# A change to a kernel

A Trainium2 kernel in Tile for eight cores. Each change is traced through the code before it is run; then its result is given, and at the end why.

## The inputs

From the reference program:

~~~python
D_MODEL = 1024
BATCH = 1
SEQ = 1024
DEPTH = 1
GRID_W = 64
CTX_LEN = 256
RET_HEADS = 8
RET_DK = 64
RET_DV = 64
RET_W = RET_HEADS * RET_DK
RET_VW = RET_HEADS * RET_DV
RET_CHUNK = 128
NA_HEADS = 8
NA_DH = 64
NA_W = NA_HEADS * NA_DH
NA_WIN_H = 8
NA_WIN_W = 16
D_FF = 4 * D_MODEL
ROPE_BASE = 10000.0
EPS = 1e-6
NEG_INF = -1e30
IN_COLS = 2 * RET_W + 2 * RET_VW + 3 * NA_W + 2 * D_MODEL
SPLIT_AT = (RET_W, 2 * RET_W, 2 * RET_W + RET_VW, 2 * RET_W + 2 * RET_VW,
            2 * RET_W + 2 * RET_VW + NA_W, 2 * RET_W + 2 * RET_VW + 2 * NA_W,
            2 * RET_W + 2 * RET_VW + 3 * NA_W)
kernel_name = 'hybrid_retention_natten_dit_block'
_drawn_inputs = setup_float32
def setup_float32(seed: int = 0) -> dict:
    key = jax.random.key(0)
    ks = jax.random.split(key, 18)
    def nrm(k, shape, s):
        return jax.random.normal(k, shape, jnp.float32) * s
    base_logit = jnp.asarray(np.log(2.0 ** (5 + np.arange(RET_HEADS)) - 1.0), jnp.float32)
    return {
        'x': nrm(ks[0], (BATCH, SEQ, D_MODEL), 1.0),
        'c': nrm(ks[1], (BATCH, D_MODEL), 1.0),
        'ctx': nrm(ks[2], (BATCH, CTX_LEN, D_MODEL), 1.0),
        'c_ctx': nrm(ks[3], (D_MODEL,), 1.0),
        'w_ada': nrm(ks[4], (DEPTH, D_MODEL, 6 * D_MODEL), 0.5 * D_MODEL ** -0.5),
        'b_ada': nrm(ks[5], (DEPTH, 6 * D_MODEL), 0.02),
        'norm_pre_mix': 1.0 + nrm(ks[6], (DEPTH, D_MODEL), 0.02),
        'norm_post_mix': 1.0 + nrm(ks[7], (DEPTH, D_MODEL), 0.02),
        'norm_pre_ffn': 1.0 + nrm(ks[8], (DEPTH, D_MODEL), 0.02),
        'norm_post_ffn': 1.0 + nrm(ks[9], (DEPTH, D_MODEL), 0.02),
        'w_in': nrm(ks[10], (DEPTH, D_MODEL, IN_COLS), D_MODEL ** -0.5),
        'ret_decay_logit': base_logit[None, None, :] + nrm(ks[11], (DEPTH, 2, RET_HEADS), 0.05),
        'w_ret_out': nrm(ks[12], (DEPTH, RET_VW, D_MODEL), RET_VW ** -0.5),
        'na_rpb': nrm(ks[13], (DEPTH, NA_HEADS, 2 * NA_WIN_H - 1, 2 * NA_WIN_W - 1), 0.02),
        'w_na_out': nrm(ks[14], (DEPTH, NA_W, D_MODEL), NA_W ** -0.5),
        'w_o': nrm(ks[15], (DEPTH, D_MODEL, D_MODEL), D_MODEL ** -0.5),
        'w_ff1': nrm(ks[16], (DEPTH, D_MODEL, D_FF), D_MODEL ** -0.5),
        'w_ff2': nrm(ks[17], (DEPTH, D_FF, D_MODEL), D_FF ** -0.5),
    }
def setup_float32(seed=0):
    import zlib
    import numpy as np
    out = dict(_drawn_inputs(seed))
    spreads = {}
    factors = {'norm_pre_mix': 4.958,
     'norm_post_mix': 22.74,
     'norm_pre_ffn': 30.889,
     'norm_post_ffn': 32.518,
     'na_rpb': 30.199}
    for name, (base, spread) in spreads.items():
        noise = np.random.default_rng([zlib.crc32(name.encode()), seed]).standard_normal(out[name].shape)
        drawn = base * np.exp(spread * noise) if base else spread * noise
        out[name] = __import__('jax').numpy.asarray(drawn.astype(out[name].dtype))
    for name, factor in factors.items():
        out[name] = (out[name] * factor).astype(out[name].dtype)
    return out
def setup_inputs():
    return {k: jnp.asarray(v).astype(jnp.bfloat16) for k, v in setup_float32(0).items()}
~~~

## The kernel

This version passes the check below. Parts that the changes do not touch are left out, as marked.

~~~python
import numpy as np
import ml_dtypes
import concourse.bass as bass
from concourse import mybir
BF = mybir.dt.bfloat16
F32 = mybir.dt.float32
ACTF = mybir.ActivationFunctionType
ALU = mybir.AluOpType
AX = mybir.AxisListType
GROUPS = [list(range(8))]
# ... lines 11 to 16 stand in the diff
    "w1_0": 0,
    "w1_1": 8192,
    "fin": 16384,
    "w1_2": 16384,
    "w1_3": 24576,
    "wf": 24576,
    "wc": 31744,
    "w1_4": 32768,
    "wgf": 36864,
# ... lines 26 to 33 left out
    "osq": 51200,
    "qq": 51200,
    "on": 53248,
    "R": 54272,
    "Rb": 56320,
    "ckw": 57344,
# ... lines 40 to 47 left out
    "qst": 65536,
    "x1": 67584,
    "kst": 67584,
    "x2": 69632,
    "tk": 16384,
# ... lines 53 to 55 left out
    "qk": 74752,
    "x5": 75776,
    "kw": 77824,
# ... lines 59 to 61 left out
    "qfb": 81920,
# ... lines 63 to 67 left out
    "gs": 86016,
# ... lines 69 to 71 left out
    "xT": 98304,
    "w2_11": 106496,
    "w2_12": 114688,
    "w7": 114688,
    "wg": 122880,
    "w2_13": 122880,
    "xcT": 126976,
# ... lines 79 to 99 left out
def _tables():
    idx = np.arange(P)
    tok = np.arange(1024)
    inv = 10000.0 ** (-np.arange(0, 32, 2, dtype=np.float32) / 32.0)
    row = (tok // 64).astype(np.float32)
    col = (tok % 64).astype(np.float32)
    ang = np.concatenate([row[:, None] * inv, col[:, None] * inv], axis=-1)
# ... lines 107 to 114 stand in the diff
    jr = np.stack([127 - idx, idx], 1).astype(np.float32)
    cr = np.stack([255 - idx, idx, 127 - idx, idx + 128], 1).astype(np.float32)
    c = idx % 64
    kc = np.arange(64)
    c0 = np.clip(c - 8, 0, 48)
# ... lines 120 to 130 stand in the diff
    x = ins["x"][0]
    w_in = ins["w_in"][0].rearrange("(k p) f -> p k f", p=P)
    w_in4 = w_in[:, :, 0:3584].rearrange("p k (s h) -> p k s h", h=512)
    w_ada = ins["w_ada"][0].rearrange("(k p) f -> p k f", p=P)
    out = outs[0][0]
    pid = nc.sync.partition_id()
# ... lines 137 to 140 left out
    with (
# ... lines 142 to 144 left out
        tc.sbuf_pool(name="work", bufs=2) as wk,
        tc.psum_pool(name="psum", bufs=2) as pp,
    ):
        def T(name, shape, dt):
            return mp.tile(shape, dt, name=name, offset=OFF[name])
        def big():
            return pp.tile([P, 1024], F32, name="big", tag="big")
        def mm():
            return pp.tile([P, 512], F32, name="mm", tag="mm")
        def tp():
            return pp.tile([P, 8, P], BF, name="tp", tag="tp")
        def flat(ap):
            return ap.rearrange("p a b -> p (a b)")
        cb = p.tile([P, cb_np.shape[1]], BF, name="cb")
        cf = p.tile([P, cf_np.shape[1]], F32, name="cf")
        identt = p.tile([P, P], BF, name="ident")
# ... lines 161 to 167 stand in the diff
        m2 = p.tile([P, 8, 4], F32, name="m2")
        G = p.tile([P, 8, 256], BF, name="G")
        yT = p.tile([P, 8, P], BF, name="yT")
        cc_cm = tc.collective(replica_groups=GROUPS, shared_outs=[ag1[:], m2[:], G[:], yT[:]], sems=4)
        cc = cc_cm.__enter__()
        def send(i, dst, src, **kw):
            return cc.remote_dma_broadcast_einops(dst, src, remote_sem=cc.sems[i], **kw)
        def recv(i, inc, dst):
            return cc.wait_inc(cc.sems[i], inc, acquire=[dst])
# ... lines 177 to 184 left out
        lg = p.tile([P, 2], BF, name="lg")
        nc.scalar.dma_start(out=lg[:], in_=ins["ret_decay_logit"].rearrange("a b c -> a (b c)").partition_broadcast(P).rearrange("p a b -> p (a b)"))
        rp = T("rp", [16, P], BF)
        ones = p.tile([P, P], BF, name="ones")
        nc.gpsimd.memset(ones[:], 1.0)
        nc.gpsimd.memset(rp[:], 0.0)
        neghalf = p.tile([P, 8], F32, name="neghalf")
        nc.gpsimd.memset(neghalf[:], -0.5)
        nc.scalar.dma_start(out=rp[1:16, 48:79], in_=ins["na_rpb"][0, 0])
        xt = []
        def loadx(i):
            t = T(f"x{i}" if i < 8 else f"c{i - 8}", [P, 1024], BF)
            nc.sync.dma_start(out=t[:], in_=x[i * P:(i + 1) * P, :] if i < 8 else ins["ctx"][0][(i - 8) * P:(i - 7) * P, :])
            xt.append(t)
        w7 = T("w7", [P, 8, 7, 64], BF)
        def loadw(slot, s):
            return nc.sync.dma_start(out=w7[:, :, slot, :], in_=w_in4[:, :, s, bass.ds(pid * 64, 64)])
# ... lines 202 to 205 left out
        nc.scalar.activation(out=warm[:], in_=ones[:, 0:1], func=ACTF.Tanh)
        pv = tp()
        nc.tensor.transpose(pv[:, 0, 0:40], v1[:], ident[0:40, 0:40])
        vc = p.tile([P, 40], F32, name="vc")
        nc.vector.tensor_copy(vc[:], pv[:, 0, 0:40])
        th = p.tile([P, 16], F32, name="th")
        nc.scalar.activation(out=th[:], in_=vc[:, 0:16], func=ACTF.Tanh, scale=0.5)
        nc.vector.tensor_scalar(out=th[:], in0=th[:], scalar1=0.5, scalar2=0.5, op0=ALU.mult, op1=ALU.add)
        sil = p.tile([P, 16], F32, name="sil")
        nc.vector.tensor_tensor(out=sil[:], in0=th[:], in1=vc[:, 0:16], op=ALU.mult)
        sl = p.tile([P, 4, 8], BF, name="sl")
# ... lines 217 to 222 stand in the diff
                nc.tensor.matmul(pa[:, 4 * j:4 * j + 4], lhsT=wada1[:, k, j * P:(j + 1) * P], rhs=sl[:, :, k], start=(k == 0), stop=(k == 7))
        pas = p.tile([P, 8], F32, name="pas")
        nc.vector.tensor_copy(pas[:], pa[:, 0:8])
        pav = pas[:].rearrange("p (j l) -> p j l", l=4)
        am = p.tile([P, 2, 2], F32, name="am")
# ... lines 228 to 233 stand in the diff
            loadx(i)
        loadw(0, 4)
        loadw(1, 5)
# ... lines 237 to 242 stand in the diff
        nc.sync.dma_start(out=wg[:], in_=w_in[:, :, bass.ds(pid * 256 + 3584, 256)])
        v2 = T("v2", [28, P], BF)
        nc.sync.dma_start(out=v2[24:28, :], in_=ins["b_ada"][0][bass.ds(pid * 512 + 2048, 512)].rearrange("(k p) -> k p", p=P))
        for j, nm in enumerate(("norm_post_mix", "norm_pre_ffn", "norm_post_ffn")):
            nc.sync.dma_start(out=v2[8 * j:8 * j + 8, :], in_=ins[nm][0].rearrange("(k p) -> k p", p=P))
        wada2 = T("wada2", [P, 8, 512], BF)
# ... lines 249 to 259 left out
        def paced(dma):
            if len(pace) > 1:
                after(dma, pace[-2])
            pace.append(dma)
# ... lines 264 to 283 left out
        xT = T("xT", [P, 8, 1024], BF)
        xcT = T("xcT", [P, 8, 256], BF)
        tk = T("tk", [P, 8, 5, 64], BF)
        wf = T("wf", [P, 8, 7, 64], BF)
        wc = T("wc", [P, 8, 5, 64], BF)
        wgf = T("wgf", [P, 8, 256], BF)
        bb = p.tile([P, 320], BF, name="bb")
        def xprep(i):
            pt = tp()
            for b in range(8):
                nc.tensor.transpose(pt[:, b, :], xt[i][:, b * P:(b + 1) * P], ident)
            nc.vector.tensor_copy(xT[:, :, i * P:(i + 1) * P] if i < 8 else xcT[:, :, (i - 8) * P:(i - 7) * P], pt[:])
            sq = wk.tile([P, 1024], BF, name="sq", tag="sq")
            nc.scalar.activation(out=sq[:], in_=xt[i][:], func=ACTF.Square, scale=1.0 / 32, accum_out=ssx[:, i:i + 1])
            nc.gpsimd.tensor_scalar(out=rsx[:, i:i + 1], in0=ssx[:, i:i + 1], scalar1=1e-6, scalar2=None, op0=ALU.add)
            nc.gpsimd.tensor_tensor(out=rsx[:, i:i + 1], in0=rsx[:, i:i + 1], in1=neghalf[:, 0:1], op=ALU.pow)
        def tokproj(t):
            ps = mm()
# ... lines 302 to 307 stand in the diff
        nc.vector.tensor_tensor(out=m1[:].rearrange("p l g -> p g l"), in0=ag1[:].rearrange("p r (j l) -> p (r j) l", l=2),
                                in1=vc[:, 24:40].unsqueeze(2).to_broadcast([P, 16, 2]), op=ALU.add)
        nc.vector.scalar_tensor_tensor(out=amul[:], in0=m1[:, :, 8:16], scalar=1.0, in1=vc[:, 16:24].unsqueeze(1).to_broadcast([P, 2, 8]), op0=ALU.add, op1=ALU.mult)
        nc.vector.tensor_copy(shb[:], m1[:, :, 0:8])
        for k in range(8):
            nc.vector.tensor_scalar(out=wf[:, k, 2:7, :], in0=w7[:, k, 2:7, :], scalar1=amul[:, 0, k:k + 1], scalar2=None, op0=ALU.mult)
        pb = mm()
        for k in range(8):
            nc.tensor.matmul(pb[:, 0:320], lhsT=shb[:, 0, k:k + 1].to_broadcast([P, P]), rhs=flat(w7[:, k, 2:7, :]), start=(k == 0), stop=(k == 7))
        xprep(0)
# ... lines 318 to 345 stand in the diff
        bt = p.tile([P, 2], F32, name="bt")
        nc.vector.tensor_copy(bt[:], pbt[:, 0:2])
        bq = p.tile([64, 1], F32, name="bq")
        nc.vector.tensor_scalar(out=bq[:], in0=bt[0:64, 0:1], scalar1=-0.125, scalar2=None, op0=ALU.mult)
        pbc = mm()
        for k in range(8):
            nc.tensor.matmul(pbc[:, 0:192], lhsT=shb[:, 1, k:k + 1].to_broadcast([P, P]), rhs=flat(w7[:, k, 2:5, :]), start=(k == 0), stop=(k == 7))
        bbc = p.tile([P, 192], BF, name="bbc")
        nc.scalar.copy(out=bbc[:], in_=pbc[:, 0:192])
        rhl = p.tile([P, 2, 10], BF, name="rhl")
        nc.vector.tensor_copy(rhl[:, 0, :], rsx[:])
        nc.vector.tensor_tensor(out=rhl[:, 1, :], in0=rsx[:], in1=rhl[:, 0, :], op=ALU.subtract)
        prs = tp()
# ... lines 359 to 438 stand in the diff
        bbg = p.tile([P, 256], BF, name="bbg")
        nc.scalar.copy(out=bbg[:], in_=pbg[:, 0:256])
        nb = T("nb", [P, 15, 64], BF)
        nc.vector.scalar_tensor_tensor(out=nb[:], in0=rt[:], scalar=-1.0, in1=cm.unsqueeze(1).to_broadcast([P, 15, 64]), op0=ALU.mult, op1=ALU.add)
        nbias = {}
        def edge_table(t, e0):
            te = T(f"nbe{t}", [P, 12, 64], BF)
            nc.gpsimd.tensor_copy(te[:, 0:8, :], nb[:, e0:e0 + 8, :])
            nc.gpsimd.memset(te[:, 8:12, :], 0.0)
            nbias[t] = te
        edge_table(0, 7)
        edge_table(1, 5)
# ... lines 451 to 458 left out
        pv2 = tp()
        nc.tensor.transpose(pv2[:, 0, 0:28], v2[:], ident[0:28, 0:28])
        gv = p.tile([P, 28], F32, name="gv")
        nc.vector.tensor_copy(gv[:], pv2[:, 0, 0:28])
        pa2 = mm()
# ... lines 464 to 468 left out
        nc.vector.tensor_tensor(out=am2[:], in0=pa2v[:, :, 0], in1=gv[:, 24:28], op=ALU.add)
        nc.vector.tensor_tensor(out=am2[:], in0=am2[:], in1=pa2v[:, :, 1], op=ALU.add)
        nM = send(1, m2[:], am2[:], repeat="R p c -> S p R c")
        loadw2(1, 2)
        loadw2(1, 3)
        ycat = T("ycat", [P, 8, P], BF)
        gs = T("gs", [P, 8, 256], BF)
        def gates(t):
# ... lines 477 to 483 stand in the diff
        def na_scores(t):
            edge = t in (0, 1, 6, 7)
            k0 = P * (0 if t < 2 else (4 if t >= 6 else t - 2))
            nl = 512 if edge else 640
            w = nl + 256
            q_ = qst[:, t * P:(t + 1) * P]
            S = big()
            nc.tensor.matmul(S[:, 0:512], lhsT=q_, rhs=kst[:, k0:k0 + 512], start=True, stop=True)
            if not edge:
                nc.tensor.matmul(S[:, 512:640], lhsT=q_, rhs=kst[:, k0 + 512:k0 + 640], start=True, stop=True)
            nc.tensor.matmul(S[:, nl:w], lhsT=q_, rhs=kcst[:], start=True, stop=True)
            sb = wk.tile([P, 896], F32, name="sb", tag="sb")
            mn = wk.tile([P, 1], F32, name="mn", tag="mn")
            nc.vector.tensor_tensor_reduce(out=sb[:, 0:w], in0=S[:, 0:w], in1=flat(nbias[t][:])[:, 0:w],
                                           scale=1.0, scalar=3e38, op0=ALU.add, op1=ALU.min, accum_out=mn[:])
            pr = wk.tile([P, 896], BF, name="pr", tag="pr")
            sm = wk.tile([P, 1], F32, name="sm", tag="sm")
            nc.scalar.activation(out=pr[:, 0:w], in_=sb[:, 0:w], func=ACTF.Exp, scale=-1.0, bias=mn[:, 0:1], accum_out=sm[:])
            nap[t] = (pr, sm, w // P, k0 // P)
        def na_transpose(t):
            pr, sm, nblk, base = nap[t]
            pt = tp()
            for j in range(nblk):
                nc.tensor.transpose(pt[:, j, :], pr[:, j * P:(j + 1) * P], ident)
            prT = wk.tile([P, 7, P], BF, name="prT", tag="prT")
            if t % 2 == 0:
                nc.vector.tensor_copy(prT[:, 0:nblk, :], pt[:, 0:nblk, :])
            else:
                nc.scalar.copy(out=prT[:, 0:nblk, :], in_=pt[:, 0:nblk, :])
            nap[t] += (prT,)
        def na_values(t):
            pr, sm, nblk, base, prT = nap[t]
            rc = wk.tile([P, 1], F32, name="rc", tag="rc")
            nc.vector.reciprocal(out=rc[:], in_=sm[:])
            on_ = mm()
            for j in range(nblk):
# ... lines 520 to 545 stand in the diff
        R = T("R", [P, 8, 64], F32)
        nc.vector.tensor_copy(R[0:64, 0, :], pst[0:64, 0:64])
        nc.vector.tensor_copy(R[64:128, 7, :], pst[64:128, 0:64])
# ... lines 549 to 569 stand in the diff
            nc.tensor.matmul(po[:, c * 64:(c + 1) * 64], lhsT=qfb[:, c, :], rhs=Rb[:, c, :], start=False, stop=True)
        osq = T("osq", [P, 8, 64], F32)
        nc.scalar.activation(out=osq[:], in_=po[:].rearrange("p (c e) -> p c e", e=64), func=ACTF.Square, scale=0.25)
        on = T("on", [P, 8, 64], BF)
# ... lines 574 to 629 stand in the diff
        yps = big()
# ... lines 631 to 637 stand in the diff
                nc.tensor.matmul(pN2[:, 0:256], lhsT=yT[64:128, h, :], rhs=wm[64:128, h, s], start=(h == 0), stop=(h == 7))
            ma = wk.tile([P, 256], BF, name="ma", tag="pr")
            nc.vector.scalar_tensor_tensor(out=ma[:], in0=Gf[:, s], scalar=1.0, in1=pR[:, 0:256], op0=ALU.add, op1=ALU.mult)
# ... lines 641 to 651 stand in the diff
                    nc.tensor.matmul(yps[:, s], lhsT=mT[:, k, :], rhs=wo[:, k, s], start=(k == 0), stop=(k == 7))
        def tp2():
# ... lines 654 to 665 stand in the diff
            nc.gpsimd.tensor_scalar(out=v[:], in0=ss[:, 0:1], scalar1=ss[:, 1:2], scalar2=1e-6, op0=ALU.add, op1=ALU.add)
            nc.gpsimd.tensor_tensor(out=o[:], in0=v[:], in1=neghalf[:, 0:1], op=ALU.pow)
        def square(src, s, acc):
            sq2 = wk.tile([P, 512], BF, name="sq2", tag="sw")
            nc.scalar.activation(out=sq2[:, 0:s.stop - s.start], in_=src[:, s], func=ACTF.Square, scale=1.0 / 32, accum_out=acc)
        H = [slice(0, 512), slice(512, 1024)]
# ... lines 672 to 676 left out
        for n in range(2):
            square(yps, H[n], ssy[:, n:n + 1])
            nc.vector.tensor_tensor(out=zt[:, H[n]], in0=yps[:, H[n]], in1=GT[0][:, H[n]], op=ALU.mult)
        rstd(rsy, ssy, "y")
        for n in range(2):
            nc.vector.scalar_tensor_tensor(out=x1[:, H[n]], in0=zt[:, H[n]], scalar=rsy[:, 0:1], in1=xown[:, H[n]], op0=ALU.mult, op1=ALU.add)
# ... lines 683 to 685 left out
        nc.vector.tensor_scalar(out=dz[:], in0=ident, scalar1=rsz[:, 0:1], scalar2=None, op0=ALU.mult)
        h2T = T("h2T", [P, 8, P], BF)
        pz = big()
        for b in range(8):
            nc.tensor.matmul(pz[:, b * P:(b + 1) * P], lhsT=x1[:, b * P:(b + 1) * P], rhs=dz[:], start=True, stop=True)
        for b in range(8):
            s = slice(b * P, (b + 1) * P)
            if b % 2 == 0:
                nc.vector.tensor_scalar(out=h2T[:, b, :], in0=pz[:, s], scalar1=amul2[:, b:b + 1], scalar2=m2f[:, 8 + b:9 + b], op0=ALU.mult, op1=ALU.add)
            else:
                nc.scalar.activation(out=h2T[:, b, :], in_=pz[:, s], func=ACTF.Identity, scale=amul2[:, b:b + 1], bias=m2f[:, 8 + b:9 + b])
        hid = []
        for q in range(8):
            ps = mm()
            for j in range(4):
                for k in range(8):
                    nc.tensor.matmul(ps[:, j * P:(j + 1) * P], lhsT=w1[q][:, k, j * P:(j + 1) * P], rhs=h2T[:, k, :], start=(k == 0), stop=(k == 7))
            r = wk.tile([P, 512], BF, name="r", tag="pr")
            nc.scalar.activation(out=r[:], in_=ps[:], func=ACTF.Relu)
            h_ = T(f"hid{q}", [P, 4, P], BF)
            nc.vector.tensor_tensor(out=flat(h_[:]), in0=r[:], in1=r[:], op=ALU.mult)
            hid.append(h_)
# ... lines 708 to 710 left out
        for i, s in enumerate((slice(0, 512), slice(512, 768), slice(768, 1024))):
            y2 = mm()
# ... lines 713 to 717 left out
            square(y2, slice(0, w), ss2[:, i:i + 1])
            nc.vector.tensor_tensor(out=zt[:, s], in0=y2[:, 0:w], in1=GT[1][:, s], op=ALU.mult)
            if i == 1:
                nc.gpsimd.tensor_tensor(out=ss2[:, 0:1], in0=ss2[:, 0:1], in1=ss2[:, 1:2], op=ALU.add)
        rstd(rs2, ss2[:, 0:3:2], "f")
        every = T("every", [P, 8, 1024], BF)
        with tc.collective(replica_groups=GROUPS, shared_outs=[every[:]], sems=1) as cc:
            for n in range(2):
                nc.vector.scalar_tensor_tensor(out=fin[:, H[n]], in0=zt[:, H[n]], scalar=rs2[:, 0:1], in1=x1[:, H[n]], op0=ALU.mult, op1=ALU.add)
            n_ = cc.remote_dma_broadcast_einops(every[:], fin[:], remote_sem=cc.sems[0], repeat="R p c -> S p R c")
# ... lines 728 to 730 left out
~~~

## The check

Each version is built for the chip and then run in the instruction-level simulator with its race detector on. The run must end, and the outputs must be finite and agree with the reference within bounds. A version can fail by a data race, a semaphore race, a deadlock, NaN or inf, wrong values, a read of memory that it has not written, or a refusal by the build. The simulator fills memory that was never written with NaN and refuses most reads of bytes that still belong to an earlier tile. Tile gives a tile its slot at its first write; tiles of one tag take their slots in the order in which the code first writes them, while other ready work may be reordered; a deadlock over slots is found when the kernel is built. The race detector takes semaphore waits and drains, with what follows from them, as order. Queue order serves between TensorE's matmuls and transposes, except in the row-tile case below; on another engine it does not order a compute instruction's write after an earlier compute instruction's read, whatever the distance. It also counts as data races, when nothing orders them, two engines on one PSUM bank and 32-partition quadrant, reads included; two matmuls from different row tiles of one tiling mode into one bank and quadrant; and two Pool instructions in which different Q7 cores both read or both write the same 16 partitions, the cores being counted from each operand's start partition. A wait on an engine's compute instruction covers its earlier compute instructions. Most reads of SBUF or PSUM bytes last written under another tensor's name are refused, padding included.

## Change 1, to the kernel above

~~~diff
--- before.py
+++ after.py
@@ -11,6 +11,7 @@
 P = 128
 BIG = 1e30
 OFF = {
+    "rbs": 51200,
     "ycat": 57856,
     "D": 49152,
     "every": 0,
@@ -107,8 +108,8 @@
     cos, sin = np.cos(ang), np.sin(ang)
     cosd = np.concatenate([cos, cos], -1).reshape(8, P, 64).transpose(1, 0, 2).reshape(P, 512)
     sind = np.concatenate([-sin, sin], -1).reshape(8, P, 64).transpose(1, 0, 2).reshape(P, 512)
-    mask = ((idx[:, None] % 10 == np.arange(10)[None, :]) & (idx[:, None] < 20)).astype(np.float32)
-    cb = np.concatenate([cosd, sind, mask], 1).astype(ml_dtypes.bfloat16)
+    cb = np.concatenate([cosd, sind], 1).astype(ml_dtypes.bfloat16)
+    sel = np.repeat((np.arange(20)[:, None] % 10 == np.arange(10)[None, :]), P, 1).astype(ml_dtypes.bfloat16)
     A = np.maximum(idx[None, :] - idx[:, None], 0).astype(np.float32)
     B = np.maximum(idx[:, None] - idx[None, :], 0).astype(np.float32)
     E = np.where(idx[:, None] < 64, idx[None, :] + 1, P - idx[None, :]).astype(np.float32)
@@ -120,11 +121,12 @@
     ok = (kc[None, :] >= c0[:, None]) & (kc[None, :] < c0[:, None] + 16)
     cm = np.where(ok, 0.0, BIG).astype(np.float32)
     cf = np.concatenate([A, B, E, jr, cr, cm], 1).astype(np.float32)
-    return np.eye(P).astype(ml_dtypes.bfloat16), cb, cf
+    return np.eye(P).astype(ml_dtypes.bfloat16), cb, cf, sel
 def kernel(tc, ins, outs):
     nc = tc.nc
-    id_np, cb_np, cf_np = _tables()
+    id_np, cb_np, cf_np, sel_np = _tables()
     id_d = nc.inline_tensor(id_np)
+    sel_d = nc.inline_tensor(sel_np)
     cb_d = nc.inline_tensor(cb_np)
     cf_d = nc.inline_tensor(cf_np)
     pad_d = nc.dram_tensor("rpb_pad", [16, 64, 128], BF)
@@ -161,7 +163,6 @@
         ident = identt[:]
         cosd = cb[:, 0:512].rearrange("p (t h) -> p t h", h=64)
         sind = cb[:, 512:1024].rearrange("p (t h) -> p t h", h=64)
-        mask = cb[0:20, 1024:1034]
         tA, tB, tE = cf[:, 0:128], cf[:, 128:256], cf[:, 256:384]
         jr, cr, cm = cf[:, 384:386], cf[:, 386:390], cf[:, 390:454]
         ag1 = p.tile([P, 8, 4], F32, name="ag1")
@@ -217,6 +218,14 @@
         silv = sil[:].rearrange("p (l k) -> p l k", l=2)
         nc.vector.tensor_copy(sl[:, 0:2, :], silv)
         nc.vector.tensor_tensor(out=sl[:, 2:4, :], in0=silv, in1=sl[:, 0:2, :], op=ALU.subtract)
+        lf = p.tile([P, 2], F32, name="lf")
+        ax = p.tile([P, 2], F32, name="ax")
+        u = p.tile([P, 2], F32, name="u")
+        nc.scalar.activation(out=ax[:], in_=lg[:], func=ACTF.Abs)
+        nc.scalar.activation(out=u[:], in_=ax[:], func=ACTF.Exp, scale=-1.0)
+        nc.vector.tensor_scalar(out=u[:], in0=u[:], scalar1=1.0, scalar2=None, op0=ALU.add)
+        nc.scalar.activation(out=ax[:], in_=u[:], func=ACTF.Ln)
+        nc.vector.tensor_scalar(out=lf[:], in0=lg[:], scalar1=0.0, scalar2=None, op0=ALU.min)
         pa = mm()
         for j in range(2):
             for k in range(8):
@@ -228,6 +237,18 @@
         am_ = nc.vector.tensor_tensor(out=am[:], in0=pav[:, :, 0:2], in1=pav[:, :, 2:4], op=ALU.add)
         n_ = send(0, ag1[:], flat(am[:]), repeat="R p c -> S p R c")
         recv(0, n_, ag1[:])
+        lv = p.tile([P, 1], F32, name="lv")
+        ln8 = p.tile([P, 1], F32, name="ln8")
+        tmp = p.tile([P, P], F32, name="mtmp")
+        dmask = p.tile([P, P], BF, name="dmask")
+        qdec = p.tile([P, P], BF, name="qdec")
+        g128 = p.tile([P, 1], F32, name="g128")
+        kd = p.tile([P, 6], F32, name="kd")
+        kde = p.tile([P, 6], F32, name="kde")
+        nc.vector.memset(ln8[:], float(-np.log(8.0)))
+        nc.vector.tensor_tensor(out=lf[:], in0=lf[:], in1=ax[:], op=ALU.subtract)
+        nc.vector.tensor_copy(lv[0:64, :], lf[0:64, 0:1])
+        nc.vector.tensor_copy(lv[64:128, :], lf[64:128, 1:2])
         after(loadw(5, 0), am_)
         loadw(6, 3)
         for i in range(4):
@@ -237,6 +258,8 @@
         nc.sync.dma_start(out=cb[:], in_=cb_d[:])
         for i in range(4, 10):
             loadx(i)
+        sel = T("D", [20, 10, P], BF)
+        nc.sync.dma_start(out=flat(sel[:]), in_=sel_d[:])
         nc.sync.dma_start(out=cf[:], in_=cf_d[:])
         nc.sync.dma_start(out=pad_d[:], in_=rp[:].unsqueeze(1).to_broadcast([16, 64, P]))
         wg = T("wg", [P, 8, 256], BF)
@@ -302,6 +325,38 @@
             for k in range(8):
                 nc.tensor.matmul(ps[:, 0:320], lhsT=xT[:, k, t * P:(t + 1) * P], rhs=flat(wf[:, k, 2:7, :]), start=(k == 0), stop=(k == 7))
             nc.vector.scalar_tensor_tensor(out=flat(tk[:, t]), in0=ps[:, 0:320], scalar=rsx[:, t:t + 1], in1=bb[:], op0=ALU.mult, op1=ALU.add)
+        qst = T("qst", [P, 1024], BF)
+        kst = T("kst", [P, 1024], BF)
+        kcst = p.tile([P, 256], BF, name="kcst")
+        sg = p.tile([P, 8, 64], BF, name="sg")
+        tg = wk.tile([P, 8, 64], BF, name="tg", tag="gp")
+        qk = T("qk", [P, 8, 3, 64], BF)
+        kw = T("kw", [P, 8, 2, 64], BF)
+        def rope(hf):
+            s = slice(hf * 4, hf * 4 + 4)
+            sw = wk.tile([P, 4, 2, 64], BF, name="sw", tag="sw")
+            for h0, h1 in ((0, 32), (32, 0)):
+                nc.vector.tensor_tensor(out=sw[:, :, :, h0:h0 + 32], in0=tk[:, s, 0:4:3, h1:h1 + 32],
+                                        in1=sind[:, s, h0:h0 + 32].unsqueeze(2).to_broadcast([P, 4, 2, 32]), op=ALU.mult)
+            nc.vector.tensor_tensor(out=qk[:, s, 0:2], in0=tk[:, s, 0:4:3, :], in1=cosd[:, s].unsqueeze(2).to_broadcast([P, 4, 2, 64]), op=ALU.mult)
+            nc.vector.tensor_tensor(out=qk[:, s, 0:2], in0=qk[:, s, 0:2], in1=sw[:], op=ALU.add)
+            nc.scalar.copy(out=qk[:, s, 2], in_=qk[:, s, 1])
+        def qkproj(n):
+            w = 512 if n < 2 else 256
+            ps = mm()
+            for k in range(8):
+                nc.tensor.matmul(ps[:, 0:w], lhsT=flat((wf if n < 2 else wc)[:, k, 0:2, :]),
+                                 rhs=xT[:, k, n * 512:(n + 1) * 512] if n < 2 else xcT[:, k, :], start=(k == 0), stop=(k == 7))
+            tt = wk.tile([P, 512], F32, name="tt", tag="sb")
+            nc.vector.tensor_tensor(out=tt[:, 0:w], in0=ps[:, 0:w], in1=rbs[:, n * 512:n * 512 + w], op=ALU.mult)
+            kd_ = kst[:, n * 512:(n + 1) * 512] if n < 2 else kcst[:]
+            l = n // 2
+            nc.scalar.activation(out=kd_[64:128], in_=tt[64:128, 0:w], func=ACTF.Identity, bias=bt[64:128, l:l + 1])
+            if n < 2:
+                s = slice(n * 512, (n + 1) * 512)
+                nc.scalar.activation(out=qst[0:64, s], in_=tt[0:64, :], func=ACTF.Identity, scale=-0.125, bias=bq[:, 0:1])
+                nc.gpsimd.tensor_copy(qst[64:128, s], qst[0:64, s])
+            nc.vector.scalar_tensor_tensor(out=kd_[0:64], in0=tt[64:128, 0:w], scalar=bt[64:128, l:l + 1], in1=kd_[64:128], op0=ALU.add, op1=ALU.subtract)
         m1 = p.tile([P, 2, 16], F32, name="m1")
         amul = p.tile([P, 2, 8], F32, name="amul")
         shb = p.tile([P, 2, 8], BF, name="shb")
@@ -318,28 +373,27 @@
         nc.scalar.copy(out=bb[:], in_=pb[:, 0:320])
         xprep(1)
         tokproj(0)
-        for t in range(2, 6):
+        for t in range(2, 10):
             xprep(t)
-            tokproj(t - 1)
+            if t < 9:
+                tokproj(t - 1)
+            if 4 <= t < 8:
+                for k in range(2 * t - 8, 2 * t - 6):
+                    nc.vector.tensor_scalar(out=wf[:, k, 0:2, :], in0=w7[:, k, 0:2, :], scalar1=amul[:, 0, k:k + 1], scalar2=None, op0=ALU.mult)
+                    nc.vector.tensor_scalar(out=wc[:, k], in0=w7[:, k, 0:5, :], scalar1=amul[:, 1, k:k + 1], scalar2=None, op0=ALU.mult)
+            if t == 6:
+                rope(0)
+        nc.vector.tensor_tensor(out=kd[:, 0:2], in0=jr, in1=lf[:], op=ALU.mult)
+        nc.vector.tensor_tensor(out=kd[:, 2:6].rearrange("p (a b) -> p a b", b=2), in0=cr.rearrange("p (a b) -> p a b", b=2),
+                                in1=lf[:].unsqueeze(1).to_broadcast([P, 2, 2]), op=ALU.mult)
+        nc.scalar.activation(out=kde[:], in_=kd[:], func=ACTF.Exp, bias=ln8[:, 0:1])
+        nc.vector.tensor_scalar(out=tmp[:], in0=tA, scalar1=lf[:, 0:1], scalar2=None, op0=ALU.mult)
+        nc.vector.scalar_tensor_tensor(out=tmp[:], in0=tB, scalar=lf[:, 1:2], in1=tmp[:], op0=ALU.mult, op1=ALU.add)
+        nc.scalar.activation(out=dmask[:], in_=tmp[:], func=ACTF.Exp, bias=ln8[:, 0:1])
+        nc.scalar.activation(out=qdec[:], in_=tE, func=ACTF.Exp, scale=lv[:, 0:1])
+        nc.scalar.activation(out=g128[:], in_=lv[:], func=ACTF.Exp, scale=128.0)
         for k in range(8):
-            nc.vector.tensor_scalar(out=wf[:, k, 0:2, :], in0=w7[:, k, 0:2, :], scalar1=amul[:, 0, k:k + 1], scalar2=None, op0=ALU.mult)
-        xprep(6)
-        tokproj(5)
-        for k in range(8):
-            nc.vector.tensor_scalar(out=wc[:, k], in0=w7[:, k, 0:5, :], scalar1=amul[:, 1, k:k + 1], scalar2=None, op0=ALU.mult)
-        xprep(7)
-        tokproj(6)
-        xprep(8)
-        tokproj(7)
-        xprep(9)
-        lf = p.tile([P, 2], F32, name="lf")
-        ax = p.tile([P, 2], F32, name="ax")
-        u = p.tile([P, 2], F32, name="u")
-        nc.scalar.activation(out=ax[:], in_=lg[:], func=ACTF.Abs)
-        nc.scalar.activation(out=u[:], in_=ax[:], func=ACTF.Exp, scale=-1.0)
-        nc.vector.tensor_scalar(out=u[:], in0=u[:], scalar1=1.0, scalar2=None, op0=ALU.add)
-        nc.scalar.activation(out=ax[:], in_=u[:], func=ACTF.Ln)
-        nc.vector.tensor_scalar(out=lf[:], in0=lg[:], scalar1=0.0, scalar2=None, op0=ALU.min)
+            nc.vector.tensor_scalar(out=wgf[:, k, :], in0=wg[:, k, :], scalar1=amul[:, 0, k:k + 1], scalar2=None, op0=ALU.mult)
         pbt = mm()
         for k in range(8):
             nc.tensor.matmul(pbt[:, 0:2], lhsT=flat(w7[:, k, 0:2, :]), rhs=shb[:, :, k], start=(k == 0), stop=(k == 7))
@@ -359,80 +413,27 @@
         nc.tensor.transpose(prs[0:20, 0, :], flat(rhl[:]), ident)
         rsT = p.tile([20, P], BF, name="rsT")
         nc.vector.tensor_copy(rsT[:], prs[0:20, 0, :])
-        D = T("D", [20, 10, P], BF)
-        nc.vector.tensor_tensor(out=D[:], in0=mask.unsqueeze(2).to_broadcast([20, 10, P]), in1=rsT[:].unsqueeze(1).to_broadcast([20, 10, P]), op=ALU.mult)
-        lv = p.tile([P, 1], F32, name="lv")
-        ln8 = p.tile([P, 1], F32, name="ln8")
-        tmp = p.tile([P, P], F32, name="mtmp")
-        dmask = p.tile([P, P], BF, name="dmask")
-        qdec = p.tile([P, P], BF, name="qdec")
-        g128 = p.tile([P, 1], F32, name="g128")
-        kd = p.tile([P, 6], F32, name="kd")
-        kde = p.tile([P, 6], F32, name="kde")
-        nc.vector.memset(ln8[:], float(-np.log(8.0)))
-        nc.vector.tensor_tensor(out=lf[:], in0=lf[:], in1=ax[:], op=ALU.subtract)
-        nc.vector.tensor_copy(lv[0:64, :], lf[0:64, 0:1])
-        nc.vector.tensor_copy(lv[64:128, :], lf[64:128, 1:2])
-        nc.vector.tensor_tensor(out=kd[:, 0:2], in0=jr, in1=lf[:], op=ALU.mult)
-        nc.vector.tensor_tensor(out=kd[:, 2:6].rearrange("p (a b) -> p a b", b=2), in0=cr.rearrange("p (a b) -> p a b", b=2),
-                                in1=lf[:].unsqueeze(1).to_broadcast([P, 2, 2]), op=ALU.mult)
-        nc.scalar.activation(out=kde[:], in_=kd[:], func=ACTF.Exp, bias=ln8[:, 0:1])
-        nc.vector.tensor_scalar(out=tmp[:], in0=tA, scalar1=lf[:, 0:1], scalar2=None, op0=ALU.mult)
-        nc.vector.scalar_tensor_tensor(out=tmp[:], in0=tB, scalar=lf[:, 1:2], in1=tmp[:], op0=ALU.mult, op1=ALU.add)
-        nc.scalar.activation(out=dmask[:], in_=tmp[:], func=ACTF.Exp, bias=ln8[:, 0:1])
-        nc.scalar.activation(out=qdec[:], in_=tE, func=ACTF.Exp, scale=lv[:, 0:1])
-        nc.scalar.activation(out=g128[:], in_=lv[:], func=ACTF.Exp, scale=128.0)
-        qst = T("qst", [P, 1024], BF)
-        kst = T("kst", [P, 1024], BF)
-        kcst = p.tile([P, 256], BF, name="kcst")
-        sg = p.tile([P, 8, 64], BF, name="sg")
-        tg = wk.tile([P, 8, 64], BF, name="tg", tag="sw")
-        qk = T("qk", [P, 8, 3, 64], BF)
-        kw = T("kw", [P, 8, 2, 64], BF)
-        def rope(hf):
-            s = slice(hf * 4, hf * 4 + 4)
-            sw = wk.tile([P, 4, 2, 64], BF, name="sw", tag="sw")
-            for h0, h1 in ((0, 32), (32, 0)):
-                nc.vector.tensor_tensor(out=sw[:, :, :, h0:h0 + 32], in0=tk[:, s, 0:4:3, h1:h1 + 32],
-                                        in1=sind[:, s, h0:h0 + 32].unsqueeze(2).to_broadcast([P, 4, 2, 32]), op=ALU.mult)
-            nc.vector.tensor_tensor(out=qk[:, s, 0:2], in0=tk[:, s, 0:4:3, :], in1=cosd[:, s].unsqueeze(2).to_broadcast([P, 4, 2, 64]), op=ALU.mult)
-            nc.vector.tensor_tensor(out=qk[:, s, 0:2], in0=qk[:, s, 0:2], in1=sw[:], op=ALU.add)
-            nc.scalar.copy(out=qk[:, s, 2], in_=qk[:, s, 1])
-        def qkproj(n):
-            w = 512 if n < 2 else 256
-            prb = mm()
-            nc.tensor.matmul(prb[:, 0:w], lhsT=ones[0:20, :], rhs=flat(D[:, 4 * n:4 * n + w // P, :]), start=True, stop=True)
-            rb = wk.tile([P, 512], F32, name="rb", tag="sq")
-            nc.scalar.copy(out=rb[:, 0:w], in_=prb[:, 0:w])
-            ps = mm()
-            for k in range(8):
-                nc.tensor.matmul(ps[:, 0:w], lhsT=flat((wf if n < 2 else wc)[:, k, 0:2, :]),
-                                 rhs=xT[:, k, n * 512:(n + 1) * 512] if n < 2 else xcT[:, k, :], start=(k == 0), stop=(k == 7))
-            tt = wk.tile([P, 512], F32, name="tt", tag="sb")
-            nc.vector.tensor_tensor(out=tt[:, 0:w], in0=ps[:, 0:w], in1=rb[:, 0:w], op=ALU.mult)
-            kd_ = kst[:, n * 512:(n + 1) * 512] if n < 2 else kcst[:]
-            l = n // 2
-            nc.scalar.activation(out=kd_[64:128], in_=tt[64:128, 0:w], func=ACTF.Identity, bias=bt[64:128, l:l + 1])
-            if n < 2:
-                s = slice(n * 512, (n + 1) * 512)
-                nc.scalar.activation(out=qst[0:64, s], in_=tt[0:64, :], func=ACTF.Identity, scale=-0.125, bias=bq[:, 0:1])
-                nc.gpsimd.tensor_copy(qst[64:128, s], qst[0:64, s])
-            nc.vector.scalar_tensor_tensor(out=kd_[0:64], in0=tt[64:128, 0:w], scalar=bt[64:128, l:l + 1], in1=kd_[64:128], op0=ALU.add, op1=ALU.subtract)
+        rb = [big(), big()]
+        for t in range(10):
+            nc.tensor.matmul(rb[t // 8][:, t % 8 * P:(t % 8 + 1) * P], lhsT=sel[:, t, :], rhs=rsT[:], start=True, stop=True)
+        rbs = T("rbs", [P, 1280], F32)
+        nc.scalar.copy(out=rbs[:, 0:1024], in_=rb[0][:])
+        nc.scalar.copy(out=rbs[:, 1024:1280], in_=rb[1][:, 0:256])
         qkproj(0)
+        qkproj(1)
         nc.scalar.activation(out=tg[:], in_=tk[:, :, 4, :], func=ACTF.Tanh, scale=0.5)
-        rope(0)
-        qkproj(1)
-        nc.vector.scalar_tensor_tensor(out=sg[:], in0=tg[:], scalar=1.0, in1=tk[:, :, 4, :], op0=ALU.add, op1=ALU.mult)
         rope(1)
         qkproj(2)
+        nc.gpsimd.tensor_scalar(out=tg[:], in0=tg[:], scalar1=1.0, scalar2=None, op0=ALU.add)
+        nc.gpsimd.tensor_tensor(out=sg[:], in0=tg[:], in1=tk[:, :, 4, :], op=ALU.mult)
+        for j in range(2):
+            nc.vector.tensor_scalar(out=kw[:, :, j, :], in0=qk[:, :, 0, :], scalar1=kde[:, j:j + 1], scalar2=None, op0=ALU.mult)
         ck = p.tile([P, 2, 3, 64], BF, name="ck")
         for t in range(2):
             ps = mm()
             for k in range(8):
                 nc.tensor.matmul(ps[:, 0:192], lhsT=xcT[:, k, t * P:(t + 1) * P], rhs=flat(wc[:, k, 2:5, :]), start=(k == 0), stop=(k == 7))
             nc.vector.scalar_tensor_tensor(out=flat(ck[:, t]), in0=ps[:, 0:192], scalar=rsx[:, 8 + t:9 + t], in1=bbc[:], op0=ALU.mult, op1=ALU.add)
-        for k in range(8):
-            nc.scalar.mul(wgf[:, k, :], wg[:, k, :], amul[:, 0, k:k + 1])
         pbg = mm()
         for k in range(8):
             nc.tensor.matmul(pbg[:, 0:256], lhsT=shb[:, 0, k:k + 1].to_broadcast([P, P]), rhs=wg[:, k, :], start=(k == 0), stop=(k == 7))
@@ -477,7 +478,7 @@
             ps = mm()
             for k in range(8):
                 nc.tensor.matmul(ps[:, 0:256], lhsT=xT[:, k, t * P:(t + 1) * P], rhs=wgf[:, k, :], start=(k == 0), stop=(k == 7))
-            gp = wk.tile([P, 256], BF, name="gp", tag="gp")
+            gp = wk.tile([P, 256], BF, name="gp", tag="sw")
             nc.vector.scalar_tensor_tensor(out=gp[:], in0=ps[:, 0:256], scalar=rsx[:, t:t + 1], in1=bbg[:], op0=ALU.mult, op1=ALU.add)
             nc.scalar.activation(out=gs[:, t, :], in_=gp[:], func=ACTF.Tanh, scale=0.5)
         nap = {}
@@ -520,26 +521,40 @@
                 vv = tk[:, base + j, 2, :] if j < nblk - 2 else ck[:, j - nblk + 2, 2, :]
                 nc.tensor.matmul(on_[:, 0:64], lhsT=prT[:, j, :], rhs=vv, start=(j == 0), stop=(j == nblk - 1))
             nc.vector.tensor_scalar(out=ycat[:, t, 64:128], in0=on_[:, 0:64], scalar1=rc[:, 0:1], scalar2=None, op0=ALU.mult)
+        m2f = m2[:].rearrange("p r j -> p (r j)")
+        amul2 = p.tile([P, 8], F32, name="amul2")
+        gg = p.tile([P, 2, 8], F32, name="gg")
+        GT = [p.tile([P, 1024], BF, name=f"gt{j}") for j in range(2)]
+        dg = []
+        def second_modulation():
+            nc.vector.scalar_tensor_tensor(out=amul2[:], in0=m2f[:, 16:24], scalar=1.0, in1=gv[:, 8:16], op0=ALU.add, op1=ALU.mult)
+            nc.vector.tensor_tensor(out=gg[:, 0, :], in0=m2f[:, 0:8], in1=gv[:, 0:8], op=ALU.mult)
+            nc.vector.tensor_tensor(out=gg[:, 1, :], in0=m2f[:, 24:32], in1=gv[:, 16:24], op=ALU.mult)
+        def gate_diag(j):
+            dg.append(wk.tile([P, 8, P], BF, name="dg", tag="sq"))
+            for b in range(8):
+                nc.vector.tensor_scalar(out=dg[j][:, b, :], in0=ident, scalar1=gg[:, j, b:b + 1], scalar2=None, op0=ALU.mult)
+        def gate_rows(j):
+            for n in range(2):
+                ps = mm()
+                nc.tensor.matmul(ps[:], lhsT=ones[:], rhs=flat(dg[j][:, 4 * n:4 * n + 4, :]), start=True, stop=True)
+                nc.scalar.copy(out=GT[j][:, n * 512:(n + 1) * 512], in_=ps[:])
         qT = T("qT", [64, 8, P], BF)
         qfb = T("qfb", [P, 8, P], BF)
         kT = T("kT", [64, 8, P], BF)
+        ckw = T("ckw", [P, 2, 2, 64], BF)
+        for t in range(2):
+            for j in range(2):
+                nc.vector.tensor_scalar(out=ckw[:, t, j, :], in0=ck[:, t, 0, :], scalar1=kde[:, 2 + 2 * t + j:3 + 2 * t + j], scalar2=None, op0=ALU.mult)
         pk = tp()
         for c in range(8):
             nc.tensor.transpose(pk[0:64, c, :], qk[:, c, 0, :], ident)
         nc.scalar.copy(out=kT[:], in_=pk[0:64])
-        for j in range(2):
-            nc.vector.tensor_scalar(out=kw[:, :, j, :], in0=qk[:, :, 0, :], scalar1=kde[:, j:j + 1], scalar2=None, op0=ALU.mult)
-        ckw = T("ckw", [P, 2, 2, 64], BF)
-        for t in range(2):
-            for j in range(2):
-                nc.vector.tensor_scalar(out=ckw[:, t, j, :], in0=ck[:, t, 0, :], scalar1=kde[:, 2 + 2 * t + j:3 + 2 * t + j], scalar2=None, op0=ALU.mult)
         pq = tp()
         for c in range(8):
             nc.tensor.transpose(pq[:, c, :], flat(qk[:, c, 1:3, :]), ident)
         nc.scalar.copy(out=qT[:], in_=pq[0:64])
-        nc.vector.tensor_tensor(out=qfb[:], in0=pq[:], in1=qdec[:].unsqueeze(1).to_broadcast([P, 8, P]), op=ALU.mult)
         na_scores(0)
-        gates(0)
         pst = mm()
         for t in range(2):
             nc.tensor.matmul(pst[:, 0:64], lhsT=flat(ckw[:, t]), rhs=ck[:, t, 1, :], start=(t == 0), stop=(t == 1))
@@ -549,21 +564,24 @@
         pss = mm()
         for c in range(8):
             nc.tensor.matmul(pss[:, c * 64:(c + 1) * 64], lhsT=flat(kw[:, c]), rhs=tk[:, c, 1, :], start=True, stop=True)
+        na_scores(1)
+        nc.vector.tensor_tensor(out=qfb[:], in0=pq[:], in1=qdec[:].unsqueeze(1).to_broadcast([P, 8, P]), op=ALU.mult)
         for c in range(1, 8):
             nc.vector.scalar_tensor_tensor(out=R[0:64, c, :], in0=R[0:64, c - 1, :], scalar=g128[0:64, 0:1], in1=pss[0:64, (c - 1) * 64:c * 64], op0=ALU.mult, op1=ALU.add)
             d = 7 - c
             nc.vector.scalar_tensor_tensor(out=R[64:128, d, :], in0=R[64:128, d + 1, :], scalar=g128[64:128, 0:1], in1=pss[64:128, (d + 1) * 64:(d + 2) * 64], op0=ALU.mult, op1=ALU.add)
         Rb = T("Rb", [P, 8, 64], BF)
         nc.scalar.copy(out=Rb[:], in_=R[:])
-        na_scores(1)
         At = T("At", [P, 8, P], BF)
         for h in range(2):
             pA = mm()
             for c in range(4):
                 nc.tensor.matmul(pA[:, c * P:(c + 1) * P], lhsT=kT[:, 4 * h + c, :], rhs=qT[:, 4 * h + c, :], start=True, stop=True)
             nc.vector.tensor_tensor(out=At[:, 4 * h:4 * h + 4], in0=pA[:].rearrange("p (c i) -> p c i", i=P), in1=dmask[:].unsqueeze(1).to_broadcast([P, 4, P]), op=ALU.mult)
-        gates(1)
         na_transpose(0)
+        gates(0)
+        na_scores(2)
+        na_values(0)
         po = mm()
         for c in range(8):
             nc.tensor.matmul(po[:, c * 64:(c + 1) * 64], lhsT=At[:, c, :], rhs=tk[:, c, 1, :], start=True, stop=False)
@@ -574,56 +592,51 @@
         ors = p.tile([P, 8], F32, name="ors")
         oss = p.tile([P, 8], F32, name="oss")
         nc.vector.tensor_copy(on[:], po[:].rearrange("p (c e) -> p c e", e=64))
-        nc.vector.tensor_reduce(out=oss[:], in_=osq[:], axis=AX.X, op=ALU.add)
-        nc.gpsimd.tensor_scalar(out=ors[:], in0=oss[:], scalar1=4e-6, scalar2=None, op0=ALU.add)
-        nc.gpsimd.tensor_tensor(out=ors[:], in0=ors[:], in1=neghalf[:], op=ALU.pow)
         nc.gpsimd.tensor_tensor(out=sg[:], in0=sg[:], in1=on[:], op=ALU.mult)
-        edge_table(6, 3)
-        edge_table(7, 1)
-        recv(1, nM, m2[:])
-        na_scores(2)
-        na_values(0)
-        nc.vector.tensor_tensor(out=ycat[:, :, 0:64], in0=sg[:], in1=ors[:].unsqueeze(2).to_broadcast([P, 8, 64]), op=ALU.mult)
         for t in range(1, 8):
-            if t < 7:
-                gates(t + 1)
             na_transpose(t)
             if t < 6:
                 na_scores(t + 2)
+            if t == 1:
+                nc.vector.tensor_reduce(out=oss[:], in_=osq[:], axis=AX.X, op=ALU.add)
+                nc.gpsimd.tensor_scalar(out=ors[:], in0=oss[:], scalar1=4e-6, scalar2=None, op0=ALU.add)
+                nc.gpsimd.tensor_tensor(out=ors[:], in0=ors[:], in1=neghalf[:], op=ALU.pow)
+                edge_table(6, 3)
+                edge_table(7, 1)
+                recv(1, nM, m2[:])
+            if t == 3:
+                nc.vector.tensor_tensor(out=ycat[:, :, 0:64], in0=sg[:], in1=ors[:].unsqueeze(2).to_broadcast([P, 8, 64]), op=ALU.mult)
+            if t < 7:
+                gates(t)
+            else:
+                py = tp()
+                for c in range(6):
+                    nc.tensor.transpose(py[:, c, :], ycat[:, c, :], ident)
+                nc.vector.tensor_copy(ysb[:, 0:6], py[:, 0:6])
+                gates(7)
+            if t == 4:
+                second_modulation()
+            if t in (5, 6):
+                gate_diag(t - 5)
+            if t == 6:
+                ysb = wk.tile([P, 8, P], BF, name="ysb", tag="sb")
             na_values(t)
-            if t == 6:
-                nG = send(2, G[:], gs[:], rearrange="R p S c -> S p R c")
-        py = tp()
-        for t in range(8):
-            nc.tensor.transpose(py[:, t, :], ycat[:, t, :], ident)
-        ysb = wk.tile([P, 8, P], BF, name="ysb", tag="sb")
-        y_ = nc.vector.tensor_copy(ysb[:], py[:])
+        py2 = tp()
+        for t in range(6, 8):
+            nc.tensor.transpose(py2[:, t, :], ycat[:, t, :], ident)
+        y_ = nc.vector.tensor_copy(ysb[:, 6:8], py2[:, 6:8])
         nY = send(3, yT[:], ysb[:], rearrange="R p S c -> S p R c")
+        nG = send(2, G[:], gs[:], rearrange="R p S c -> S p R c")
+        recv(3, nY, yT[:])
         recv(2, nG, G[:])
-        recv(3, nY, yT[:])
         cc_cm.__exit__(None, None, None)
         after(loadw1(2), y_)
         for i in range(3, 8):
             loadw1(i)
         for n, q in ((0, 0), (0, 1), (0, 2), (0, 3), (1, 0), (1, 1)):
             loadw2(n, q)
-        m2f = m2[:].rearrange("p r j -> p (r j)")
-        amul2 = p.tile([P, 8], F32, name="amul2")
-        nc.vector.scalar_tensor_tensor(out=amul2[:], in0=m2f[:, 16:24], scalar=1.0, in1=gv[:, 8:16], op0=ALU.add, op1=ALU.mult)
-        gg = p.tile([P, 2, 8], F32, name="gg")
-        nc.vector.tensor_tensor(out=gg[:, 0, :], in0=m2f[:, 0:8], in1=gv[:, 0:8], op=ALU.mult)
-        nc.vector.tensor_tensor(out=gg[:, 1, :], in0=m2f[:, 24:32], in1=gv[:, 16:24], op=ALU.mult)
-        GT = []
-        for j in range(2):
-            dg = wk.tile([P, 8, P], BF, name="dg", tag="sq")
-            for b in range(8):
-                nc.vector.tensor_scalar(out=dg[:, b, :], in0=ident, scalar1=gg[:, j, b:b + 1], scalar2=None, op0=ALU.mult)
-            gt = p.tile([P, 1024], BF, name=f"gt{j}")
-            for n in range(2):
-                ps = mm()
-                nc.tensor.matmul(ps[:], lhsT=ones[:], rhs=flat(dg[:, 4 * n:4 * n + 4, :]), start=True, stop=True)
-                nc.scalar.copy(out=gt[:, n * 512:(n + 1) * 512], in_=ps[:])
-            GT.append(gt)
+        gate_rows(0)
+        gate_rows(1)
         Gf = flat(G[:])
         mt = wk.tile([P, 1024], BF, name="mt", tag="sq")
         mT = wk.tile([P, 8, P], BF, name="mT", tag="sq")
@@ -631,7 +644,6 @@
         def merge(q):
             s = slice(q * 256, (q + 1) * 256)
             pR = mm()
-            pN = pR[:, 256:512]
             pN2 = tp2()
             for h in range(8):
                 nc.tensor.matmul(pR[:, 0:256], lhsT=yT[0:64, h, :], rhs=wm[0:64, h, s], start=(h == 0), stop=(h == 7))
@@ -641,11 +653,12 @@
             mb = wk.tile([P, 256], BF, name="mb", tag="prT")
             nc.vector.scalar_tensor_tensor(out=mb[:], in0=Gf[:, 1024 + q * 256:1024 + (q + 1) * 256], scalar=1.0, in1=pN2[:, 0:256], op0=ALU.add, op1=ALU.mult)
             nc.vector.tensor_tensor(out=mt[:, s], in0=ma[:], in1=mb[:], op=ALU.add)
-        def merge_out(q):
+        def merge_t(q):
             pt = tp()
             for b in range(2):
                 nc.tensor.transpose(pt[:, b, :], mt[:, (q * 2 + b) * P:(q * 2 + b + 1) * P], ident)
             nc.scalar.mul(mT[:, q * 2:q * 2 + 2, :], pt[:, 0:2, :], 0.5)
+        def merge_o(q):
             for k in range(2 * q, 2 * q + 2):
                 for n in range(2):
                     s = slice(n * 512, (n + 1) * 512)
@@ -654,12 +667,16 @@
             return pp.tile([P, 1024], F32, name="big", tag="big")
         merge(0)
         merge(1)
-        merge_out(0)
+        merge_t(0)
         merge(2)
-        merge_out(1)
+        merge_t(1)
+        merge_o(0)
         merge(3)
-        merge_out(2)
-        merge_out(3)
+        merge_t(2)
+        merge_o(1)
+        merge_t(3)
+        merge_o(2)
+        merge_o(3)
         zt = T("zt", [P, 1024], F32)
         def rstd(o, ss, tag):
             v = p.tile([P, 1], F32, name="v" + tag)
~~~

### Trace

1. Hunks in order.
- OFF gains `"rbs": 51200`.
- `_tables`: `mask` leaves `cb` (now 1024 columns), and `sel`, 20 x 1280, becomes its own inline tensor.
- `lf`, `ax`, `u` move before `pa`; `lv`, `ln8`, the `lf` subtraction and the tile names move after `recv(0, ...)`.
- `sel = T("D", [20, 10, P])` is loaded on the sync queue between the x loads and `cf`.
- `rope` and `qkproj` are defined earlier; `tg` goes to tag `gp`, `gp` to tag `sw`; `rbs` replaces `rb`.
- The xprep loop now runs 2..9, with the `wf`/`wc` scaling and `rope(0)` inside. `kd`, `dmask`, `qdec`, `g128` and `wgf` follow it.
- `rb = [big(), big()]`, ten matmuls and two ACT copies fill `rbs`; `sg` goes to Pool; `kw` and `ckw` move earlier.
- Attention loop: `gates`, `na_values(0)`, `recv(1)`, edge tables 6 and 7, modulation, `gate_diag`, and a split `py`/`py2` move.
- Send and receive 2 follow 3; `merge_out` splits into `merge_t` and `merge_o`.

2. Selector values. `np.repeat(..., P, 1)` gives column t*128+m = (k%10 == t). The product `lhsT=sel[:, t, :]`, `rhs=rsT[:]` is rsT[t]+rsT[10+t] on every output row. `flat(rhl)` puts hi at 0..9 and lo at 10..19, so this is the rstd of token t*128+i. K=20 at partition 0 and M=128 are legal.

3. Banks. t=0..7 fill `rb[0]` (4096 bytes, two banks), and t=8,9 the first 1024 bytes of `rb[1]`. Each matmul has start=True with disjoint columns and accumulates nothing. The Trainium skill's PSUM page says a first matmul clears bits, not data, so neighbours survive. Big takes 4 banks, mm 2, tp 2: eight in all. `rbs[:, 1024:1280]` covers n=2, w=256.

4. Do `sel` and `rbs` overlap? `sel` spans 49152..51712 and `rbs` 51200..56320, so the rows for t=8,9 lie under `rbs`. The first copy needs only t=0..7 for its data. However, `rbs` takes its space at its first write, after the release of `sel`, and a release depends on every accessor, t=9 included. That holds the copy back. `osq` (51200..53248), `on` (..54272) and `R` (..56320) come after `qkproj(2)`, the last reader of `rbs`. `Rb` starts at 56320.

5. Early tenancy of 49152. Tiles loaded before `D` and read after its use in the old code could not share its bytes. The offset of `rp`, read by the `pad_d` DMA just behind `sel` on the same queue, is not printed, so that case stays undecided.

6. Scaling loop: t=4 gives k=0,1; t=5 gives 2,3; t=7 gives 6,7. All eight k are written before `qkproj(0)`. `rope(0)` at t=6 follows `tokproj(5)` and reads `tk[:, 0:4]`. `qk` spans 74752..77824, over `x5` and the slot before it; `xprep(4)` and `xprep(5)` precede. `kw` at 77824 is written after all xpreps.

7. Decay values: `lf`, `ax`, `lv` and `ln8` are written before `kd`, `dmask` and `g128` read them, and the DMA into `cf` is issued before those reads. `bt`, `bq` and `rbs` are bound before the first `qkproj` call.

8. Tag changes. `gp` tiles grow from 512 to 1024 bytes, so two slots add 1 KiB; no total can be formed. `sw` carries rope's tiles, then eight `gp` tiles, each released by a nearby read, then `sq2`.

9. Do the slots deadlock? `sm(t+2)` needs `sm(t)`, read by the reciprocal in `na_values(t)`, which is issued later. Between them DVE has `gp(t)`, whose slot needs Tanh(t-2), ahead of that Exp on ACT. At t=5,6 `dg` takes the `sq` slots, idle since xprep(9). `pr(t+2)` follows `na_transpose(t)`. No cycle forms.

10. `na_values(0)` now precedes the `po` matmuls. `on_` holds one mm slot and `po` can take the other after `gates(0)` drops its tile. `ycat` is 57856..59904; its neighbours in OFF are not printed. If `At` were beneath, the `ycat` write would wait for the `po` matmuls, which do not need `ycat`.

11. `ysb`: at t=7 `py` transposes c=0..5. `na_values(0..5)` are issued by t=5, and the left halves are written at t=3 from `sg` and `ors` (set at t=1). `py2` fills 6:8 after `na_values(7)`, so the whole tile is written before the send.

12. Gates: 0, then 1..6, then 7; `gs` is complete before `send(2)`. Sends 2 and 3 have separate semaphores, each with its own `recv` before `cc_cm.__exit__`. `m2` is first read at t=4, behind `recv(1, nM, m2[:])` at t=1. `edge_table(6)` at t=1 precedes `na_scores(6)` at t=4.

13. Pool: is `tg` plus 1 safe behind `nc.gpsimd.tensor_copy(qst[64:128, s], qst[0:64, s])`? The copy writes partitions 64..127 with cores counted from 64, so cores 0..3; the `tg` write uses cores 4..7 there. The Trainium skill's GPSIMD page says consecutive Pool instructions are no barrier between cores. No printed data dependency joins the pair, since the inputs of `tg` come from ACT. The tiles are different, and Tile generates all semaphores; whether it adds a wait for this pair is not shown. The old `edge_table(0)` also followed the copy with no printed chain. This stays a residual risk, not a shown fault.

14. Pool operands are all in SBUF. Rounding `tg`+1 to bf16 before the multiply costs little. The PSUM reads (`pq`, `po`, `rb`) stay on DVE and ACT.

15. Merge: `merge_t(q)` precedes `merge_o(q)`; k runs 0..7 with start at 0 and stop at 7. `yps` is first written after the third `pN2`, takes one big slot, and `merge(3)` uses the other. `mt` and `mT` follow `gate_rows`, which releases both `dg` tiles.

16. Weighing: no certain fault appears. The riskiest new access is `rbs` over `sel`'s last 512 bytes, closed by the release that waits for `lhsT=sel[:, t, :]` at t=9. Next come the Pool pair of step 13 and the hidden offset of `rp`. The forecast is a pass, with moderate confidence.

Verdict before the run: it passes the check (chance of passing: 68 in 100).

### Result

The version passed the check.

## Why change 1 passed

A near version read memory that it had not written, or went out of bounds:

~~~text
concourse.bass_interp.WorkerFailure: Worker process crashed during simulation: 1 (exit code 1), 2 (exit code 1), 3 (exit code 1), 4 (exit code 1), 5 (exit code 1), 6 (exit code 1), 7 (exit code 1), 8 (exit code 1)
Worker 1 raised RuntimeError: Attempt to read data for sbuf tensor sg_267 (id: 70) accessed memory that's uninitialized
(The other workers' errors are in this exception's `raised`, and on stderr.)
~~~

From that version to this one:

~~~diff
--- before.py
+++ after.py
@@ -330,5 +330,5 @@
         kcst = p.tile([P, 256], BF, name="kcst")
         sg = p.tile([P, 8, 64], BF, name="sg")
-        tg = wk.tile([P, 8, 64], BF, name="tg", tag="sw")
+        tg = wk.tile([P, 8, 64], BF, name="tg", tag="gp")
         qk = T("qk", [P, 8, 3, 64], BF)
         kw = T("kw", [P, 8, 2, 64], BF)
@@ -425,4 +425,6 @@
         rope(1)
         qkproj(2)
+        nc.gpsimd.tensor_scalar(out=tg[:], in0=tg[:], scalar1=1.0, scalar2=None, op0=ALU.add)
+        nc.gpsimd.tensor_tensor(out=sg[:], in0=tg[:], in1=tk[:, :, 4, :], op=ALU.mult)
         for j in range(2):
             nc.vector.tensor_scalar(out=kw[:, :, j, :], in0=qk[:, :, 0, :], scalar1=kde[:, j:j + 1], scalar2=None, op0=ALU.mult)
@@ -477,5 +479,5 @@
             for k in range(8):
                 nc.tensor.matmul(ps[:, 0:256], lhsT=xT[:, k, t * P:(t + 1) * P], rhs=wgf[:, k, :], start=(k == 0), stop=(k == 7))
-            gp = wk.tile([P, 256], BF, name="gp", tag="gp")
+            gp = wk.tile([P, 256], BF, name="gp", tag="sw")
             nc.vector.scalar_tensor_tensor(out=gp[:], in0=ps[:, 0:256], scalar=rsx[:, t:t + 1], in1=bbg[:], op0=ALU.mult, op1=ALU.add)
             nc.scalar.activation(out=gs[:, t, :], in_=gp[:], func=ACTF.Tanh, scale=0.5)
~~~

The change drops the DVE line that filled `sg` from `tg` and `tk[:, :, 4, :]`, and two Pool lines take its place: `tg` plus 1 in place, then `nc.gpsimd.tensor_tensor(out=sg[:], in0=tg[:], in1=tk[:, :, 4, :], op=ALU.mult)`. This is the only printed write of `sg` ahead of `nc.gpsimd.tensor_tensor(out=sg[:], in0=sg[:], in1=on[:], op=ALU.mult)`, which reads all of it; the result then feeds `ycat[:, :, 0:64]`.

The near version lacks exactly those two Pool lines; its other differences are the tags of `tg` and `gp`. Its run stops at "Attempt to read data for sbuf tensor sg_267 ... uninitialized". The message names the tensor but not the instruction. The in-place multiply by `on` is the likely reader, being the first one printed. The two lines put a full write, [P, 8, 64], under the same name before that read, and Tile orders the read behind the write.

The rule, that bytes must be written before they are read, comes from the check and the message. On a chip the near version would take whatever those bytes held and give wrong output; that was not run. Whether the tag edits alone would pass was not run.

The trace in hindsight. The pass was reached without naming the place that mattered. Step 1's "`sg` goes to Pool" records the new producer, and step 13 examines the `tg` line only for core overlap; no step says who writes `sg` before the multiply by `on`, though step 11 relies on `sg`.

No step that carries the forecast is false. Step 10's remark that the neighbours of `ycat` in OFF are not printed is too broad: `ckw`, 57344..57856, is printed and ends where `ycat` begins. Recounted: `sel` 49152..51712, `rbs` 51200..56320, two `gp` slots growing from 512 to 1024 bytes each, all hold.

The result settles step 13's Pool pair and step 9's slots for the checker, and step 4's release. Step 5 on `rp` and step 10 on `At` under `ycat` rested on unprinted offsets; the pass shows no refusal there.

To carry over. When a change moves an elementwise step to another engine and removes the old line, find the new line that writes that buffer in full before its first read, above all where that read is an in-place update.
